# A change to a kernel

A Trainium2 kernel in raw Bass. Each change is traced through the code before it is run; then its result is given, and at the end why.

## The inputs

From the reference program:

~~~python
D_MODEL = 1024
BATCH = 1
SEQ = 512
DEPTH = 1
HEAD_DIM = 64
N_HEADS_SB = 8
N_HEADS_FOX = 8
D_SB = N_HEADS_SB * HEAD_DIM
D_FOX = N_HEADS_FOX * HEAD_DIM
D_FF = 2816
CONV_WIDTH = 3
Q_BLOCK = 128
LN_EPS = 1e-5
DEEPNORM_ALPHA = (2.0 * DEPTH) ** 0.25
DEEPNORM_BETA = (8.0 * DEPTH) ** -0.25
FORGET_BIAS_MEAN = 3.0
SPLIT_SIZES = (D_SB, D_SB, D_SB, D_FOX, D_FOX, D_FOX, N_HEADS_FOX, D_MODEL, D_MODEL)
SPLIT_POINTS = tuple(int(v) for v in np.cumsum(SPLIT_SIZES)[:-1])
N_IN = int(sum(SPLIT_SIZES))
kernel_name = 'hybrid_stickbreak_fox_convglu_deepnorm'
_drawn_inputs = setup_inputs
def setup_inputs(seed: int = 0) -> dict:
    key = jax.random.key(seed)
    ks = jax.random.split(key, 16)
    f32 = jnp.float32
    x = jax.random.normal(ks[0], (BATCH, SEQ, D_MODEL), f32)
    col_scale = np.ones((N_IN,), np.float32)
    bounds = (0,) + SPLIT_POINTS + (N_IN,)
    for idx in (2, 5):
        col_scale[bounds[idx]:bounds[idx + 1]] = DEEPNORM_BETA
    bias_offset = np.zeros((N_IN,), np.float32)
    bias_offset[bounds[6]:bounds[7]] = FORGET_BIAS_MEAN
    w_in = jax.random.normal(ks[1], (DEPTH, D_MODEL, N_IN), f32) * D_MODEL ** -0.5 * jnp.asarray(col_scale)
    b_in = 0.02 * jax.random.normal(ks[2], (DEPTH, N_IN), f32) + jnp.asarray(bias_offset)
    w_proj_sb = jax.random.normal(ks[3], (DEPTH, D_SB, D_MODEL), f32) * D_SB ** -0.5 * DEEPNORM_BETA
    w_proj_fox = jax.random.normal(ks[4], (DEPTH, D_FOX, D_MODEL), f32) * D_FOX ** -0.5 * DEEPNORM_BETA
    w_out = jax.random.normal(ks[5], (DEPTH, D_MODEL, D_MODEL), f32) * D_MODEL ** -0.5 * DEEPNORM_BETA
    ln1_g = 1.0 + 0.02 * jax.random.normal(ks[6], (DEPTH, D_MODEL), f32)
    ln1_b = 0.02 * jax.random.normal(ks[7], (DEPTH, D_MODEL), f32)
    w_up = jax.random.normal(ks[8], (DEPTH, D_MODEL, 2 * D_FF), f32) * D_MODEL ** -0.5
    w_conv = jax.random.normal(ks[9], (DEPTH, CONV_WIDTH, D_FF), f32) * CONV_WIDTH ** -0.5
    b_conv = 0.02 * jax.random.normal(ks[10], (DEPTH, D_FF), f32)
    w_down = jax.random.normal(ks[11], (DEPTH, D_FF, D_MODEL), f32) * D_FF ** -0.5 * DEEPNORM_BETA
    ln2_g = 1.0 + 0.02 * jax.random.normal(ks[12], (DEPTH, D_MODEL), f32)
    ln2_b = 0.02 * jax.random.normal(ks[13], (DEPTH, D_MODEL), f32)
    return {'x': x, 'w_in': w_in, 'b_in': b_in, 'w_proj_sb': w_proj_sb,
            'w_proj_fox': w_proj_fox, 'w_out': w_out, 'ln1_g': ln1_g, 'ln1_b': ln1_b,
            'w_up': w_up, 'w_conv': w_conv, 'b_conv': b_conv, 'w_down': w_down,
            'ln2_g': ln2_g, 'ln2_b': ln2_b}
def setup_inputs(seed=0):
    import zlib
    import numpy as np
    out = dict(_drawn_inputs(seed))
    spreads = {}
    factors = {'ln1_b': 2.741, 'b_conv': 8.0, 'ln2_g': 2.892, 'ln2_b': 2.747}
    for name, (base, spread) in spreads.items():
        noise = np.random.default_rng([zlib.crc32(name.encode()), seed]).standard_normal(out[name].shape)
        drawn = base * np.exp(spread * noise) if base else spread * noise
        out[name] = __import__('jax').numpy.asarray(drawn.astype(out[name].dtype))
    for name, factor in factors.items():
        out[name] = (out[name] * factor).astype(out[name].dtype)
    return out
~~~

## The kernel

This version passes the check below. Parts that the changes do not touch are left out, as marked.

~~~python
import concourse.bass as bass
from concourse import mybir
from contextlib import ExitStack
P = 128
D_MODEL = 1024
SEQ = 512
HEAD_DIM = 64
D_SB = 512
D_FOX = 512
N_FORGET = 8
D_FF = 2816
CONV_WIDTH = 3
LN_EPS = 1e-5
ALPHA = 2.0 ** 0.25
KB = D_MODEL // P
SB = SEQ // P
FB = D_FF // P
PAIRS = D_SB // P
HALVES = 2 * PAIRS
NG = 2 * KB
BIG = 1e30
N_F = KB
N_QK0 = N_F + 1
N_PAIR = N_QK0 + 4
N_LAST = N_PAIR + 8 * (PAIRS - 1)
N_MERGE = N_LAST + 4
N_UP = N_MERGE + 2 * KB
N_DOWN = N_UP + 2 * FB
N_BLOCKS = N_DOWN + FB
# ... lines 30 to 32 left out
COL_G = COL_QK + 4 * PAIRS
COL_F = COL_G + NG
COL_CW = COL_F + 1
COL_CB = COL_CW + CONV_WIDTH * FB
COL_SEL = COL_CB + FB
# ... lines 38 to 41 left out
FLAT = 1280
def layer(nc, xT, x_tok, w_stream, cols, rows, square, out):
# ... lines 44 to 46 left out
    K = 1024
# ... lines 48 to 56 left out
    xT_hi = at("xT_hi", [P, KB, SEQ], f32r, area_x)
    xT_lo = at("xT_lo", [P, KB, SEQ], f32r, area_x + 16 * K)
    mT_hi = at("mT_hi", [P, KB, SEQ], f32r, area_x)
    mT_lo = at("mT_lo", [P, KB, SEQ], f32r, area_x + 16 * K)
    a_hi = at("a_hi", [P, W_SLOTS, SEQ], f32r, area_x)
    a_lo = at("a_lo", [P, W_SLOTS, SEQ], f32r, area_x + 8 * K)
    oT_hi = at("oT_hi", [P, KB, SEQ], f32r, area_o)
    oT_lo = at("oT_lo", [P, KB, SEQ], f32r, area_o + 16 * K)
    x1T_hi = at("x1T_hi", [P, KB, SEQ], f32r, area_o)
    x1T_lo = at("x1T_lo", [P, KB, SEQ], f32r, area_o + 16 * K)
    xT_raw = at("xT_raw", [P, KB, SEQ], f32, area_g)
    f_e = at("f_e", [P, SEQ], f32, area_g + 16 * K)
    f_min = at("f_min", [P, SEQ], f32, area_g + 18 * K)
    f_log = at("f_log", [P, SEQ], f32, area_g + 20 * K)
    f_zero = at("f_zero", [P, SEQ], f32, area_g + 22 * K)
    f_cum = at("f_cum", [P, SEQ], f32, area_g + 24 * K)
    f_hi = at("f_hi", [P, SEQ], f32r, area_g + 26 * K)
    f_lo = at("f_lo", [P, SEQ], f32r, area_g + 28 * K)
    f_tmp = at("f_tmp", [P, SEQ], f32, area_g + 30 * K)
    g_all = at("g_all", [P, NG, SEQ], f32, area_g)
# ... lines 77 to 79 left out
    qk_hi = at("qk_hi", [P, 4, SEQ], f32r, area_a + 16 * K)
    qk_lo = at("qk_lo", [P, 4, SEQ], f32r, area_a + 24 * K)
    qk_t = at("qk_t", [P, 2, SEQ], f32, area_a + 32 * K)
# ... lines 83 to 85 left out
    sb_lo = at("sb_lo", [P, FLAT], f32r, area_a + 44 * K)
    sb_hi = at("sb_hi", [P, FLAT], f32r, area_a + 49 * K)
    fx_p = at("fx_p", [P, FLAT], f32, area_a + 54 * K)
    fx_hi = at("fx_hi", [P, FLAT], f32r, area_a + 54 * K)
    fx_lo = at("fx_lo", [P, FLAT], f32r, area_a + 59 * K)
    f_rhs = at("f_rhs", [P, SEQ], f32r, area_a + 64 * K)
    f_sel = at("f_sel", [P, SEQ], f32r, area_a + 66 * K)
# ... lines 93 to 96 left out
    mg_t = at("mg_t", [P, 2, SEQ], f32, area_a + 64 * K)
    aT = at("aT", [P, FB, SEQ], f32, area_a)
    conv = at("conv", [P, 2, SEQ], f32, area_a + 44 * K)
    gelu = at("gelu", [P, 2, SEQ], f32, area_a + 48 * K)
    f_lhs = at("f_lhs", [P, SEQ], f32, area_c)
# ... lines 102 to 108 left out
    q_bias = at("q_bias", [P, 4 * PAIRS], f32, small)
    fx_nmax = at("fx_nmax", [P, SB], f32, small + 64)
    fx_sum = at("fx_sum", [P, SB], f32, small + 96)
    fx_rec = at("fx_rec", [P, SB], f32, small + 128)
    bn_parts = at("bn_parts", [P, 2, 6], f32, small + 160)
    bn_mv = at("bn_mv", [P, 2], f32, small + 224)
    ln_var = at("ln_var", [P, 1], f32, small + 256)
    ln_log = at("ln_log", [P, 1], f32, small + 288)
    ln_r0 = at("ln_r0", [P, 1], f32, small + 320)
    ln_nt = at("ln_nt", [P, 1], f32, small + 352)
    ln_r = at("ln_r", [P, 1], f32, small + 384)
# ... lines 120 to 127 stand in the diff
            return ps[:, 512 * i:512 * (i + 1)]
        SB_PS, FX_PS = 0, 3 * 512
        def sem(name):
            return ctx.enter_context(nc.semaphore(name))
        raw_in = [sem(f"raw_in{i}") for i in range(W_SLOTS)]
        x_in = [sem(f"x_in{k}") for k in range(KB)]
        const_in, vb_in, row_in = sem("const_in"), sem("vb_in"), sem("row_in")
        tok_in = [sem(f"tok_in{s}") for s in range(SB)]
        stored = sem("stored")
        hi_ready, lo_ready = sem("hi_ready"), sem("lo_ready")
        block_done = sem("block_done")
        xhi_ready, xlo_ready = sem("xhi_ready"), sem("xlo_ready")
        const_ready = sem("const_ready")
        v_ready = sem("v_ready")
        f_absed, f_exped, f_lned = sem("f_absed"), sem("f_exped"), sem("f_lned")
        f_mined, f_logged, f_cumed = sem("f_mined"), sem("f_logged"), sem("f_cumed")
        f_split, f_lo_done, f_part, f_ready = sem("f_split"), sem("f_lo_done"), sem("f_part"), sem("f_ready")
        block_read = sem("block_read")
        qk_biased, qk_hi_done, qk_split = sem("qk_biased"), sem("qk_hi_done"), sem("qk_split")
        v_hi_done, v_split = sem("v_hi_done"), sem("v_split")
        sel_ready = sem("sel_ready")
        sb_scored, sb_summed, sb_mixed = sem("sb_scored"), sem("sb_summed"), sem("sb_mixed")
        sb_absed, sb_exped, sb_lned, sb_weighed = (sem("sb_absed"), sem("sb_exped"), sem("sb_lned"),
                                                   sem("sb_weighed"))
        sb_soft, sb_soft_hi, sb_soft_split = sem("sb_soft"), sem("sb_soft_hi"), sem("sb_soft_split")
        sb_w_hi, sb_w_split = sem("sb_w_hi"), sem("sb_w_split")
        fx_scored, fx_turned, fx_mixed = sem("fx_scored"), sem("fx_turned"), sem("fx_mixed")
        fx_maxed, fx_exped, fx_inverted, fx_normed = (sem("fx_maxed"), sem("fx_exped"), sem("fx_inverted"),
                                                      sem("fx_normed"))
        fx_w_hi, fx_w_split = sem("fx_w_hi"), sem("fx_w_split")
# ... lines 158 to 164 stand in the diff
                                                                sem("ln_halved"), sem("ln_scale"))
        ln_normed, ln_gained, ln_done = sem("ln_normed"), sem("ln_gained"), sem("ln_done")
        x1_turned, x1_hi_done, x1_split = sem("x1_turned"), sem("x1_hi_done"), sem("x1_split")
        cv_biased, cv_one, cv_done, gelu_done = sem("cv_biased"), sem("cv_one"), sem("cv_done"), sem("gelu_done")
        act_ready, a_hi_done, a_split = sem("act_ready"), sem("a_hi_done"), sem("a_split")
        USED_PAIRS = N_MERGE
# ... lines 171 to 176 stand in the diff
            def load(n, slot):
                sp.dma_start(w_raw[:, slot, :], w_stream[ds(n, 1), :, :].rearrange("o p c -> p (o c)")
                             if not isinstance(n, int) else w_stream[n, :, :]).then_inc(raw_in[slot], 16)
            def load_x(k):
                sp.dma_start(xT_raw[:, k, :], xT[k, :, :]).then_inc(x_in[k], 16)
            for k in range(W_SLOTS):
# ... lines 183 to 186 left out
            sp.dma_start(col[:], cols).then_inc(const_in, 16)
            sp.dma_start(ident[:], square[:, 0, :]).then_inc(const_in, 16)
            sp.dma_start(sq_raw[:], square).then_inc(const_in, 16)
            sp.dma_start(vb_row[:], rows[0, :].partition_broadcast(P)).then_inc(vb_in, 16)
            with sp.Fori(0, (N_LAST + 3 - W_SLOTS) // 4) as i:
                for j in range(4):
                    sp.wait_ge(block_done, 4 * i + (j + 1))
                    load(4 * i + (4 + j), j)
            for n in range(N_LAST + 3, N_MERGE + 3):
                sp.wait_ge(block_done, n - 3)
                load(n, n % 4)
            sp.wait_ge(block_done, N_MERGE)
            load(N_MERGE + 3, (N_MERGE + 3) % 4)
            with sp.Fori(0, 3) as i:
                for j in range(2):
                    sp.wait_ge(block_done, 2 * i + (USED_PAIRS + 1 + j))
                    load(4 * i + (N_MERGE + 4 + 2 * j), (N_MERGE + 2 * j) % 4)
                    sp.wait_ge(lo_ready, 4 * i + (N_MERGE + 2 + 2 * j))
                    load(4 * i + (N_MERGE + 5 + 2 * j), (N_MERGE + 1 + 2 * j) % 4)
            for j in range(2):
                sp.wait_ge(block_done, USED_MERGE - 1 + j)
# ... lines 208 to 214 stand in the diff
                    for r in range(4):
                        sp.dma_start(ln_rows[:, r, :], rows[1 + r, :].partition_broadcast(P)).then_inc(row_in, 16)
            with sp.Fori(0, (N_BLOCKS - N_UP - 4) // 4) as i:
                for j in range(4):
                    sp.wait_ge(block_done, 4 * i + (USED_MERGE + 1 + j))
                    load(4 * i + (N_UP + 4 + j), (N_UP + j) % 4)
            for n in range(N_UP + 4 + (N_BLOCKS - N_UP - 4) // 4 * 4, N_BLOCKS):
                sp.wait_ge(block_done, n - W_SLOTS - UP_LAG + 1)
                load(n, n % 4)
            for s in range(SB):
                sp.wait_ge(ln_done, SB + s + 1)
                sp.dma_start(out[P * s:P * (s + 1), :], x1[:, s, :]).then_inc(stored, 16)
            sp.wait_ge(stored, 16 * SB)
# ... lines 228 to 253 left out
        def _(act):
# ... lines 255 to 258 left out
            def arrived(n, slot, turn):
                act.wait_ge(raw_in[slot], turn * 16 + 16)
            def high(n, slot, turn, used):
                arrived(n, slot, turn)
# ... lines 263 to 282 left out
            def read_qk(pair, j, bank_, done, free):
                act.wait_ge(block_done, done)
                if free is not None:
                    act.wait_ge(qk_split, free)
                bias = (q_bias if j % 2 == 0 else col)[:, ds(pair * 4 + j, 1)]
                nc.scalar.activation(qk_t[:, j % 2, :], bank(bank_), ACT.Identity, bias=bias,
                                     scale=HEAD_DIM ** -0.5 if j % 2 == 0 else 1.0).then_inc(block_read, 1)
            act.wait_ge(const_ready, 1)
            for j in range(4):
                high_in_order(N_QK0 + j + 3)
                read_qk(0, j, 6 + j % 2, N_QK0 + j + 1, j - 1 if j >= 2 else None)
            def read_block(pair, place, blocks, n):
                kind, index, bank_ = blocks[place]
                if kind == "gate":
                    act.wait_ge(block_done, n + 1)
                    nc.scalar.activation(g_all[:, ds(index, 1), :].rearrange("p o c -> p (o c)"), bank(bank_),
                                         ACT.Identity, bias=col[:, ds(COL_G + index, 1)]).then_inc(block_read, 1)
                else:
                    read_qk(pair + 1, index, bank_, n + 1, (pair + 1) * 4 + (index - 1))
# ... lines 302 to 308 stand in the diff
                nc.scalar.activation(sb_t[:], sb_t[:], ACT.Exp, scale=-1.0).then_inc(sb_exped, 1)
                act.wait_ge(sb_exped, h + 1)
                nc.scalar.activation(sb_t[:], sb_t[:], ACT.Ln, bias=1.0).then_inc(sb_lned, 1)
# ... lines 312 to 318 stand in the diff
                    nc.scalar.activation(fx_p[:, off:off + width], ps[:, FX_PS + off:FX_PS + off + width], ACT.Exp,
                                         bias=fx_nmax[:, r:r + 1],
                                         accum_out=fx_sum[:, r:r + 1]).then_inc(fx_exped, 1)
                if 1 in blocks:
                    highs(1)
                    read_block(pair, 1, blocks, at_place[1])
                act.wait_ge(sb_summed, h + 1)
                nc.scalar.activation(sb_t[:], ps[:, SB_PS:SB_PS + FLAT], ACT.Exp).then_inc(sb_weighed, 1)
                if 2 in blocks:
                    highs(2)
                    read_block(pair, 2, blocks, at_place[2])
                act.wait_ge(fx_turned, h + 1)
                nc.scalar.activation(fx_hi[:], ps[:, FX_PS:FX_PS + FLAT], ACT.Copy).then_inc(fx_w_hi, 1)
                if 3 in blocks:
# ... lines 333 to 342 stand in the diff
                    def highs(place, n0=n0, e=e):
                        m = N_PAIR + 4 * e + place + 3
                        high(None, m % 4, pair * 2 + m // 4, pair * 8 + (m - 3))
                    half(pair, e, loop_blocks(pair)[e], n0, highs)
            for e in range(2):
                def highs(place, e=e):
                    n = N_LAST + 2 * e + (place // 2) + 3
                    if n <= N_MERGE:
# ... lines 351 to 358 stand in the diff
                        gate = g_all[:, ds(2 * i + (j + KB * b), 1), :].rearrange("p o c -> p (o c)")
                        nc.scalar.activation(gate, gate, ACT.Sigmoid).then_inc(gated, 1)
                    m = N_MERGE + 1 + 2 * j
                    arrived(None, m % 4, i + m // 4)
                    nc.scalar.activation(wout_hi[:, ds(2 * i + j, 1), :].rearrange("p o c -> p (o c)"),
                                         w_raw[:, m % 4, :], ACT.Copy).then_inc(hi_ready, 1)
# ... lines 365 to 383 left out
            x1_high(SB - 1)
            table(SET_GELU)
            with act.Fori(0, FB // 2) as i:
                for j in range(2):
                    f = 2 * i + j
                    for g in range(2):
# ... lines 390 to 396 stand in the diff
                                         ).then_inc(cv_biased, 1)
                    act.wait_ge(cv_done, f + 1)
# ... lines 399 to 405 stand in the diff
            a_high(0, 0)
            a_high(1, 1)
            for f in range(2):
                a_high(f + 2, f + 2)
                n = N_DOWN + f + 3
                high(n, n % 4, n // 4, n - W_SLOTS - UP_LAG + 1)
            with act.Fori(0, (FB - RESIDENT - 2) // 4) as i:
# ... lines 413 to 417 left out
            for f in range(FB - RESIDENT, FB):
                if f + 2 < FB:
# ... lines 420 to 426 left out
        def _(dve):
            def split_lo(out_lo, whole, part_hi):
                return nc.vector.tensor_tensor(out_lo, whole, plain(part_hi), ALU.subtract)
            for k in range(KB):
                dve.wait_ge(xhi_ready, k + 1)
                split_lo(xT_lo[:, k, :], xT_raw[:, k, :], xT_hi[:, k, :]).then_inc(xlo_ready, 1)
            dve.wait_ge(const_in, 48)
            nc.vector.tensor_scalar(q_bias[:], col[:, COL_QK:COL_QK + 4 * PAIRS], HEAD_DIM ** -0.5, None,
# ... lines 435 to 458 left out
            split_lo(f_lo[:], f_cum[:], f_hi[:]).then_inc(f_lo_done, 1)
            dve.wait_ge(f_lo_done, 1)
            for k, (side, c0) in enumerate(((f_rhs, COL_SEL), (f_lhs, COL_SEL + 3))):
                if k:
                    dve.wait_ge(f_ready, k)
                nc.vector.tensor_scalar(f_tmp[:], plain(f_lo[:]), col[:, c0 + 1:c0 + 2], col[:, c0 + 2:c0 + 3],
                                        ALU.mult, ALU.add).then_inc(f_part, 1)
                dve.wait_ge(f_part, k + 1)
# ... lines 467 to 491 stand in the diff
                        nc.vector.tensor_copy(v_hi[:, b, :, :], v_pair).then_inc(v_hi_done, 1)
                        dve.wait_ge(v_hi_done, pair * 2 + (b + 1))
                        split_lo(v_lo[:, b, :, :], v_pair, v_hi[:, b, :, :]).then_inc(v_split, 1)
                dve.wait_ge(sb_lned, h + 1)
                nc.vector.scalar_tensor_tensor(sb_t[:], ps[:, SB_PS:SB_PS + FLAT], 0.0, sb_t[:], ALU.max,
                                               ALU.add).then_inc(sb_soft, 1)
                dve.wait_ge(sb_soft, h + 1)
# ... lines 499 to 514 stand in the diff
                    off, width = FX_OFF[r], P * (r + 1)
# ... lines 516 to 532 stand in the diff
                    where = (rows_, ds(pair + PAIRS * b, 1))
                    last = split_lo(oT_lo[where].rearrange("p o c -> p (o c)"),
# ... lines 535 to 559 stand in the diff
                                                ALU.mult).then_inc(done, 1)
                    dve.wait_ge(mg_a, d + 1)
                    dve.wait_ge(mg_b, d + 1)
                    nc.vector.tensor_tensor(mg_t[:, 0, :], mg_t[:, 0, :], mg_t[:, 1, :], ALU.add).then_inc(mg_sum, 1)
                    dve.wait_ge(mg_sum, d + 1)
                    m_hi = mT_hi[:, ds(d, 1), :].rearrange("p o c -> p (o c)")
                    nc.vector.tensor_copy(m_hi, mg_t[:, 0, :]).then_inc(mg_hi, 1)
# ... lines 567 to 574 stand in the diff
                    nc.vector.scalar_tensor_tensor(part, part, ALPHA, bank(banks[half_]), ALU.mult,
                                                   ALU.add).then_inc(ln_added, 1)
                for half_ in range(2):
                    dve.wait_ge(ln_added, 2 * k + half_ + 1)
                    nc.vector.bn_stats(bn_parts[:, half_, :],
                                       x1[:, s, 512 * half_:512 * (half_ + 1)]).then_inc(ln_stated, 1)
# ... lines 581 to 599 left out
            def x1_low(s):
                for half_ in range(2):
                    dve.wait_ge(x1_hi_done, 2 * s + half_ + 1)
                    where = (slice(None), slice(4 * half_, 4 * half_ + 4), slice(P * s, P * (s + 1)))
                    split_lo(x1T_lo[where], bank(2 * s + half_).rearrange("p (k c) -> p k c", c=P),
                             x1T_hi[where]).then_inc(x1_split, 1)
            dve.wait_ge(row_in, 64)
            for s in range(SB):
                dve.wait_ge(tok_in[s], 16)
                dve.wait_ge(out_done, s + 1)
                layer_norm(s, s, (2 * s, 2 * s + 1), 0, 1)
                if s > 0:
# ... lines 612 to 618 stand in the diff
                    for t, (before, after) in ((1, (cv_biased, cv_one)), (2, (cv_one, cv_done))):
                        dve.wait_ge(before, f + 1)
                        nc.vector.scalar_tensor_tensor(
                            conv[:, j, t:SEQ], ps[:, 512 * 2 * j:512 * (2 * j + 1) - t],
                            col[:, ds(f * CONV_WIDTH + (COL_CW + CONV_WIDTH - 1 - t), 1)], conv[:, j, t:SEQ],
                            ALU.mult, ALU.add).then_inc(after, 1)
                    dve.wait_ge(gelu_done, f + 1)
# ... lines 626 to 633 stand in the diff
                         a_hi[:, slot, :]).then_inc(a_split, 1)
            for f in range(2):
                a_low(f, f)
            with dve.Fori(0, (FB - 2) // 4) as i:
                for j in range(4):
                    a_low(4 * i + (j + 2), (j + 2) % 4)
# ... lines 640 to 643 left out
        def _(pe):
# ... lines 645 to 652 left out
            def column_block(n, slot, bank_):
                weight_ready(n)
                for k in range(KB):
                    w = (slice(None), slot, slice(P * k, P * (k + 1)))
                    last = split_product(bank(bank_), w_hi[w], w_lo[w], xT_hi[:, k, :], xT_lo[:, k, :],
                                         k == 0, k == KB - 1)
                last.then_inc(block_done, 1)
# ... lines 660 to 667 left out
                last.then_inc(block_done, 1)
            pe.wait_ge(v_ready, 1)
            column_block(N_F, N_F % 4, 0)
            for j in range(4):
                if j < 2:
                    pe.wait_ge(v_ready, 2 + j)
# ... lines 674 to 681 stand in the diff
                    if place not in blocks:
                        return
# ... lines 684 to 697 stand in the diff
                for k_part, q_part, first in ((qk_hi, qk_hi, True), (qk_hi, qk_lo, False), (qk_lo, qk_hi, False)):
                    for r in (0, 1, 2, 3):
                        o = SB_PS + SB_OFF[r]
                        product(ps[:, o:o + P * (SB - r)], k_part[hd, 1, P * r:P * (r + 1)],
                                q_part[hd, 0, P * r:SEQ], start=first and r < 3)
                for r in range(SB):
                    o = SB_PS + SB_OFF[r]
                    last = product(ps[:, o:o + P], ident_bf[:], mask_bf[:, 0, :])
# ... lines 706 to 712 stand in the diff
                    product(ps[:, o:o + width], f_sel[:, P * r:P * (r + 1)], f_rhs[:, 0:width], start=r > 0)
                for q_part, k_part in ((qk_hi, qk_hi), (qk_hi, qk_lo), (qk_lo, qk_hi)):
                    for r in (3, 2, 1, 0):
                        o, width = FX_PS + FX_OFF[r], P * (r + 1)
                        product(ps[:, o:o + width], q_part[hd, 2, P * r:P * (r + 1)], k_part[hd, 3, 0:width])
                for r in range(SB):
                    o = FX_PS + FX_OFF[r] + P * r
                    last = product(ps[:, o:o + P], ident_bf[:], mask_bf[:, 1, :])
                last.then_inc(fx_scored, 1)
                fill(1)
                pe.wait_ge(sb_soft_split, h + 1)
                for part in (sb_hi, sb_lo):
                    for r in range(SB):
                        o = SB_OFF[r]
                        product(ps[:, SB_PS + o:SB_PS + o + P * (SB - r)], neg_tri[:], part[:, o:o + P * (SB - r)])
                for part in (sb_hi, sb_lo):
                    for r in range(SB - 1):
                        for r2 in range(r + 1, SB):
                            o, o2, width = SB_OFF[r] + P * (r2 - r), SB_OFF[r2], P * (SB - r2)
# ... lines 732 to 738 stand in the diff
                        last = nc.tensor.transpose(ps[:, o:o + P], fx_p[:, FX_OFF[r] + P * c:FX_OFF[r] + P * (c + 1)],
                                                   ident[:])
# ... lines 741 to 749 stand in the diff
                        span = (slice(None), slice(o, o + P * (SB - r)))
# ... lines 751 to 769 stand in the diff
                                             oT_lo[:, k, :], k % PAIRS == 0, k % PAIRS == PAIRS - 1)
                    last.then_inc(block_done, 1)
            def turn(s):
                pe.wait_ge(ln_done, s + 1)
                for k in range(KB):
# ... lines 775 to 781 stand in the diff
                    for k in range(KB):
                        ms = (slice(None), k, slice(P * s, P * (s + 1)))
                        ws = (slice(None), k, slice(512 * half_, 512 * (half_ + 1)))
                        last = split_product(bank(2 * s + half_), mT_hi[ms], mT_lo[ms], wout_hi[ws], wout_lo[ws],
                                             k == 0, k == KB - 1)
                last.then_inc(out_done, 1)
                if s > 0:
                    turn(s - 1)
            turn(SB - 1)
# ... lines 791 to 797 stand in the diff
                        for k in range(KB):
                            w = (slice(None), m % 4, slice(P * k, P * (k + 1)))
                            last = split_product(bank(2 * j + g), w_hi[w], w_lo[w], x1T_hi[:, k, :],
                                                 x1T_lo[:, k, :], k == 0, k == KB - 1)
                        last.then_inc(block_done, 1)
            def down(s, f, slot_a, slot_w):
                for half_ in range(2):
                    as_ = (slice(None), slot_a, slice(P * s, P * (s + 1)))
                    ws = (slice(None), slot_w, slice(512 * half_, 512 * (half_ + 1)))
                    last = split_product(bank(DOWN_BANKS[s][half_]), a_hi[as_], a_lo[as_], w_hi[ws], w_lo[ws],
                                         isinstance(f, int) and f == 0, isinstance(f, int) and f == FB - 1)
                return last
            def down_block(f, slot_a, slot_w):
                pe.wait_ge(a_split, f + 1)
# ... lines 812 to 818 stand in the diff
                down_block(f, f, (N_DOWN + f) % 4)
            with pe.Fori(0, (FB - RESIDENT - 2) // 4) as i:
                for j in range(4):
                    down_block(4 * i + (j + 2), (j + 2) % 4, (N_DOWN + 2 + j) % 4)
            pe.wait_ge(a_split, FB)
            weight_ready(N_BLOCKS - 1)
            for s in range(SB):
                for f in range(FB - RESIDENT, FB):
# ... lines 827 to 832 left out
def loop_blocks(pair):
    gates = {pl: ("gate", pair * 4 + pl, 6 + pl % 2) for pl in range(4)}
    next_qk = {pl: ("qk", pl, 6 + pl % 2) for pl in range(4)}
    return gates, next_qk
LAST_BLOCKS = [{0: ("gate", NG - 4 + 2 * e, 6), 2: ("gate", NG - 3 + 2 * e, 7)} for e in range(2)]
def kernel(x, w_in, b_in, w_proj_sb, w_proj_fox, w_out, ln1_g, ln1_b, w_up, w_conv, b_conv, w_down, ln2_g, ln2_b):
# ... lines 839 to 852 left out
    qk = lambda p: [columns(w_in, c + P * p) for c in (q_sb, k_sb, q_fx, k_fx)]
    gate = lambda g: columns(w_in, g0 + P * g)
    stream += qk(0)
    for p in range(PAIRS - 1):
        stream += [gate(4 * p + j) for j in range(4)] + qk(p + 1)
# ... lines 858 to 860 left out
    for f in range(FB):
        stream += [columns(w_up, P * f), columns(w_up, D_FF + P * f)]
    stream += [w_down[P * f:P * (f + 1)] for f in range(FB)]
# ... lines 864 to 870 left out
    vectors = [b_in[c + P * p:c + P * (p + 1)] for p in range(PAIRS) for c in (q_sb, k_sb, q_fx, k_fx)]
    vectors += [b_in[g0 + P * g:g0 + P * (g + 1)] for g in range(NG)]
    vectors += [b_in[f0:f0 + N_FORGET][head_of]]
    vectors += [w_conv[t, P * f:P * (f + 1)] for f in range(FB) for t in range(CONV_WIDTH)]
    vectors += [b_conv[P * f:P * (f + 1)] for f in range(FB)]
# ... lines 876 to 881 left out
    arrays = {"xT_in": x2.T.reshape(KB, P, SEQ), "x_tok_in": x2, "w_stream_in": np.stack(stream), "cols_in": cols,
# ... lines 883 to 887 left out
    out = nc.dram_tensor("out_dram", (SEQ, D_MODEL), mybir.dt.float32, kind="ExternalOutput").ap()
    layer(nc, *args, out)
    result = run_bass_kernel_spmd(nc, [arrays], core_ids=[0])
    return result.results[0]["out_dram"].reshape(1, SEQ, D_MODEL)
~~~

## The check

Each version is built for the chip and then run in the instruction-level simulator with its race detector on. The run must end, and the outputs must be finite and agree with the reference within bounds. A version can fail by a data race, a semaphore race, a deadlock, NaN or inf, wrong values, a read of memory that it has not written, or a refusal by the build. The simulator fills memory that was never written with NaN and refuses most reads of bytes that still belong to an earlier tile.

## Change 1, to the kernel above

~~~diff
--- before.py
+++ after.py
@@ -120,8 +120,6 @@
     assert COL_MASK + N_FORGET == N_COLS and 4 * N_COLS <= 576
     def plain(ap):
         return ap.bitcast(f32)
-    def q(ap):
-        return ap
     with ExitStack() as ctx:
         ps = ctx.enter_context(nc.psum_tensor("ps", [P, 8 * 512], f32))
         def bank(i):
@@ -158,7 +156,6 @@
         o_hi_done, o_split = [sem("sb_o_hi"), sem("fx_o_hi")], [sem("sb_o_split"), sem("fx_o_split")]
         gated = sem("gated")
         mg_a, mg_b, mg_sum, mg_hi, merged = sem("mg_a"), sem("mg_b"), sem("mg_sum"), sem("mg_hi"), sem("merged")
-        merge_bank_free, up_bank_free = sem("merge_bank_free"), sem("up_bank_free")
         out_done = sem("out_done")
         ln_added, ln_stated, ln_aggred, ln_vared = sem("ln_added"), sem("ln_stated"), sem("ln_aggred"), sem("ln_vared")
         ln_logged, ln_rooted, ln_newton, ln_halved, ln_scale = (sem("ln_logged"), sem("ln_rooted"), sem("ln_newton"),
@@ -171,6 +168,9 @@
         USED_MERGE = USED_PAIRS + KB
         USED_UP = USED_MERGE + 2 * FB
         UP_LAG = N_UP - USED_MERGE
+        FREE = 1
+        FREE_MERGE = 4
+        FREE_ACT = 2
         block = ctx.enter_context(nc.Block())
         @block.sync
         def _(sp):
@@ -208,7 +208,7 @@
                 load(N_UP + 2 * j, (N_UP + 2 * j) % 4)
                 sp.wait_ge(lo_ready, N_UP - 2 + 2 * j)
                 load(N_UP + 1 + 2 * j, (N_UP + 1 + 2 * j) % 4)
-            sp.wait_ge(merged, KB)
+            sp.wait_ge(merged, KB + FREE_MERGE)
             for s in range(SB):
                 sp.dma_start(x1[:, s, :], x_tok[P * s:P * (s + 1), :]).then_inc(tok_in[s], 16)
                 if s == 0:
@@ -302,7 +302,7 @@
             def half(pair, e, blocks, n0, highs):
                 h = pair * 2 + e
                 at_place = {pl: n0 + k for k, pl in enumerate(sorted(blocks))}
-                act.wait_ge(sb_mixed, h)
+                act.wait_ge(sb_mixed, h + FREE)
                 act.wait_ge(sb_scored, h + 1)
                 nc.scalar.activation(sb_t[:], ps[:, SB_PS:SB_PS + FLAT], ACT.Abs).then_inc(sb_absed, 1)
                 act.wait_ge(sb_absed, h + 1)
@@ -312,7 +312,7 @@
                 if 0 in blocks:
                     highs(0)
                     read_block(pair, 0, blocks, at_place[0])
-                act.wait_ge(fx_mixed, h)
+                act.wait_ge(fx_mixed, h + FREE)
                 act.wait_ge(fx_maxed, h * SB + SB)
                 for r in range(SB):
                     off, width = FX_OFF[r], P * (r + 1)
@@ -333,10 +333,12 @@
                     highs(3)
                     read_block(pair, 3, blocks, at_place[3])
                 for b, mixed in ((0, sb_mixed), (1, fx_mixed)):
-                    act.wait_ge(mixed, h + 1)
+                    act.wait_ge(mixed, h + FREE + 1)
                     rows_ = slice(HEAD_DIM * e, HEAD_DIM * (e + 1))
                     nc.scalar.activation(oT_hi[rows_, ds(pair + PAIRS * b, 1), :].rearrange("p o c -> p (o c)"),
                                          ps[rows_, 512 * (6 + b):512 * (7 + b)], ACT.Copy).then_inc(o_hi_done[b], 1)
+            act.sem_inc(sb_weighed, FREE)
+            act.sem_inc(fx_exped, FREE * SB)
             with act.Fori(0, PAIRS - 1) as pair:
                 for e in range(2):
                     n0 = pair * 8 + (N_PAIR + 4 * e)
@@ -351,8 +353,8 @@
                         high_in_order(n)
                 half(PAIRS - 1, e, LAST_BLOCKS[e], N_LAST + 2 * e, highs)
             table(SET_SIGMOID)
-            act.wait_ge(sb_mixed, HALVES)
-            act.wait_ge(fx_mixed, HALVES)
+            act.wait_ge(sb_mixed, HALVES + FREE)
+            act.wait_ge(fx_mixed, HALVES + FREE)
             with act.Fori(0, KB // 2) as i:
                 for j in range(2):
                     for b in range(2):
@@ -390,7 +392,7 @@
                         m = N_UP + 2 * j + g + 3
                         high(None, m % 4, i + m // 4, 4 * i + (m - W_SLOTS - UP_LAG + 1))
                     act.wait_ge(block_done, 4 * i + (USED_MERGE + 2 * j + 1))
-                    act.wait_ge(up_bank_free, f + 1)
+                    act.wait_ge(act_ready, f + 1)
                     nc.scalar.activation(conv[:, j, :], bank(2 * j), ACT.Identity,
                                          bias=col[:, ds(COL_CB + f, 1)],
                                          scale=col[:, ds(f * CONV_WIDTH + (COL_CW + CONV_WIDTH - 1), 1)]
@@ -399,7 +401,7 @@
                     nc.scalar.activation(gelu[:, j, :], conv[:, j, :], ACT.Gelu).then_inc(gelu_done, 1)
             table(SET_LN_EXP)
             def a_high(f, slot):
-                act.wait_ge(act_ready, f + 1)
+                act.wait_ge(act_ready, f + (FREE_ACT + 1))
                 act.wait_ge(block_done, f + (USED_UP - W_SLOTS + 1))
                 nc.scalar.activation(a_hi[:, slot, :], aT[:, ds(f, 1), :].rearrange("p o c -> p (o c)"),
                                      ACT.Copy).then_inc(a_hi_done, 1)
@@ -467,25 +469,27 @@
                 nc.vector.scalar_tensor_tensor(side[:], plain(f_hi[:]), col[:, c0:c0 + 1], f_tmp[:], ALU.mult,
                                                ALU.add).then_inc(f_ready, 1)
             dve.wait_ge(f_ready, 2)
-            def split_qk(j, m):
-                dve.wait_ge(qk_hi_done, m)
-                dve.wait_ge(block_read, READ_OF_QK(m, j))
+            def split_qk(j, m, read):
+                dve.wait_ge(block_read, read)
                 nc.vector.tensor_copy(qk_hi[:, j, :], qk_t[:, j % 2, :]).then_inc(qk_hi_done, 1)
                 dve.wait_ge(qk_hi_done, m + 1)
                 split_lo(qk_lo[:, j, :], qk_t[:, j % 2, :], qk_hi[:, j, :]).then_inc(qk_split, 1)
-            def READ_OF_QK(m, j):
-                return m + 1 if isinstance(m, int) else read_of(m, j)
-            read_of = None
             for j in range(4):
-                split_qk(j, j)
-            def half(pair, e, qk, gate_reads):
+                split_qk(j, j, j + 1)
+            def split_next(pair, j):
+                if j < 2:
+                    dve.wait_ge(sb_scored, pair * 2 + 2)
+                else:
+                    dve.wait_ge(fx_scored, pair * 2 + (2 + FREE))
+                split_qk(j, pair * 4 + (4 + j), pair * 8 + (4 + 4 + j + 1))
+            def half(pair, e, qk):
                 h = pair * 2 + e
-                dve.wait_ge(fx_scored, h)
+                dve.wait_ge(fx_scored, h + FREE)
                 nc.vector.tensor_scalar(f_sel[:], f_lhs[:], col[:, ds(COL_MASK + h, 1)], None,
                                         ALU.mult).then_inc(sel_ready, 1)
                 if e == 0:
-                    dve.wait_ge(sb_mixed, h)
-                    dve.wait_ge(fx_mixed, h)
+                    dve.wait_ge(sb_mixed, h + FREE)
+                    dve.wait_ge(fx_mixed, h + FREE)
                     for b in range(2):
                         dve.wait_ge(v_ready, 2 * SB)
                         v_pair = v_all[:, :, ds(pair * P + D_SB * b, P)]
@@ -499,16 +503,16 @@
                 nc.vector.tensor_copy(sb_hi[:], sb_t[:]).then_inc(sb_soft_hi, 1)
                 dve.wait_ge(sb_soft_hi, h + 1)
                 split_lo(sb_lo[:], sb_t[:], sb_hi[:]).then_inc(sb_soft_split, 1)
-                dve.wait_ge(fx_scored, h + 1)
-                dve.wait_ge(fx_exped, h * SB)
+                dve.wait_ge(fx_scored, h + FREE + 1)
+                dve.wait_ge(fx_exped, h * SB + FREE * SB)
                 for r in range(SB):
                     off, width = FX_OFF[r], P * (r + 1)
                     nc.vector.tensor_reduce(fx_nmax[:, r:r + 1], ps[:, FX_PS + off:FX_PS + off + width], AX.X,
                                             ALU.max, negate=True).then_inc(fx_maxed, 1)
                 if qk:
-                    split_qk_at(pair, 0)
-                dve.wait_ge(fx_exped, h * SB + SB)
-                dve.wait_ge(fx_normed, h * SB)
+                    split_next(pair, 0)
+                dve.wait_ge(fx_exped, h * SB + (FREE + 1) * SB)
+                dve.wait_ge(fx_normed, h * SB + FREE * SB)
                 nc.vector.reciprocal(fx_rec[:], fx_sum[:]).then_inc(fx_inverted, 1)
                 dve.wait_ge(fx_inverted, h + 1)
                 for r in range(SB):
@@ -516,17 +520,17 @@
                     nc.vector.tensor_scalar(fx_p[:, off:off + width], fx_p[:, off:off + width],
                                             fx_rec[:, r:r + 1], None, ALU.mult).then_inc(fx_normed, 1)
                 if qk:
-                    split_qk_at(pair, 1)
-                dve.wait_ge(sb_weighed, h + 1)
+                    split_next(pair, 1)
+                dve.wait_ge(sb_weighed, h + FREE + 1)
                 nc.vector.tensor_copy(sb_hi[:], sb_t[:]).then_inc(sb_w_hi, 1)
                 dve.wait_ge(sb_w_hi, h + 1)
                 split_lo(sb_lo[:], sb_t[:], sb_hi[:]).then_inc(sb_w_split, 1)
                 if qk:
-                    split_qk_at(pair, 2)
+                    split_next(pair, 2)
                 dve.wait_ge(fx_w_hi, h + 1)
                 split_lo(fx_lo[:], ps[:, FX_PS:FX_PS + FLAT], fx_hi[:]).then_inc(fx_w_split, 1)
                 if qk:
-                    split_qk_at(pair, 3)
+                    split_next(pair, 3)
                 for b in range(2):
                     dve.wait_ge(o_hi_done[b], h + 1)
                     rows_ = slice(HEAD_DIM * e, HEAD_DIM * (e + 1))
@@ -535,25 +539,24 @@
                                     ps[rows_, 512 * (6 + b):512 * (7 + b)],
                                     oT_hi[where].rearrange("p o c -> p (o c)"))
                     last.then_inc(o_split[b], 1)
-            def split_qk_at(pair, j):
-                m = pair * 4 + (4 + j)
-                dve.wait_ge(block_read, pair * 8 + (4 + 4 + j + 1))
-                dve.wait_ge(sb_scored if j < 2 else fx_scored, pair * 2 + 2)
-                nc.vector.tensor_copy(qk_hi[:, j, :], qk_t[:, j % 2, :]).then_inc(qk_hi_done, 1)
-                dve.wait_ge(qk_hi_done, m + 1)
-                split_lo(qk_lo[:, j, :], qk_t[:, j % 2, :], qk_hi[:, j, :]).then_inc(qk_split, 1)
+            dve.sem_inc(fx_normed, FREE * SB)
+            dve.sem_inc(fx_w_split, FREE)
+            dve.sem_inc(o_split[0], FREE)
+            dve.sem_inc(o_split[1], FREE)
             with dve.Fori(0, PAIRS - 1) as pair:
                 for e in range(2):
-                    half(pair, e, e == 1, None)
+                    half(pair, e, e == 1)
             for e in range(2):
-                half(PAIRS - 1, e, False, None)
-            dve.wait_ge(o_split[1], HALVES)
-            nc.vector.memset(fx_rec[:], 0.0).then_inc(merge_bank_free, 4)
+                half(PAIRS - 1, e, False)
+            dve.wait_ge(o_split[0], HALVES + FREE)
+            dve.wait_ge(o_split[1], HALVES + FREE)
+            dve.sem_inc(merged, FREE_MERGE)
             with dve.Fori(0, 2) as i:
                 for j in range(4):
                     d = 4 * i + j
                     dve.wait_ge(block_done, d + (USED_PAIRS + 1))
                     dve.wait_ge(gated, d * 2 + 2)
+                    dve.wait_ge(merged, d + FREE_MERGE)
                     for b, done in ((0, mg_a), (1, mg_b)):
                         nc.vector.tensor_tensor(mg_t[:, b, :], bank(MERGE_BANKS[j] + b),
                                                 g_all[:, ds(d + KB * b, 1), :].rearrange("p o c -> p (o c)"),
@@ -567,8 +570,6 @@
                     dve.wait_ge(mg_hi, d + 1)
                     split_lo(mT_lo[:, ds(d, 1), :].rearrange("p o c -> p (o c)"), mg_t[:, 0, :],
                              m_hi).then_inc(merged, 1)
-                    dve.wait_ge(merged, d + 1)
-                    nc.vector.memset(fx_rec[:], 0.0).then_inc(merge_bank_free, 1)
             def layer_norm(s, k, banks, gain, shift):
                 for half_ in range(2):
                     part = x1[:, s, 512 * half_:512 * (half_ + 1)]
@@ -612,7 +613,7 @@
                     x1_low(s - 1)
             x1_low(SB - 1)
             dve.wait_ge(x1_split, 2 * SB)
-            nc.vector.memset(fx_rec[:], 0.0).then_inc(up_bank_free, 2)
+            dve.sem_inc(act_ready, FREE_ACT)
             with dve.Fori(0, FB // 2) as i:
                 for j in range(2):
                     f = 2 * i + j
@@ -626,8 +627,6 @@
                     dve.wait_ge(block_done, 4 * i + (USED_MERGE + 2 * j + 2))
                     nc.vector.tensor_tensor(aT[:, ds(f, 1), :].rearrange("p o c -> p (o c)"), bank(2 * j + 1),
                                             gelu[:, j, :], ALU.mult).then_inc(act_ready, 1)
-                    dve.wait_ge(act_ready, f + 1)
-                    nc.vector.memset(fx_rec[:], 0.0).then_inc(up_bank_free, 1)
             def a_low(f, slot):
                 dve.wait_ge(a_hi_done, f + 1)
                 split_lo(a_lo[:, slot, :], aT[:, ds(f, 1), :].rearrange("p o c -> p (o c)"),
@@ -674,8 +673,10 @@
                 else:
                     pe.wait_ge(block_read, j - 1)
                 column_block(N_QK0 + j, (N_QK0 + j) % 4, 6 + j % 2)
-            def half(pair, e, blocks, n0, b0):
+            def half(pair, e, blocks, turn, first):
                 h = pair * 2 + e
+                n0 = turn + first
+                b0 = turn + (first - N_QK0)
                 hd = slice(HEAD_DIM * e, HEAD_DIM * (e + 1))
                 order = sorted(blocks)
                 def fill(place):
@@ -684,14 +685,13 @@
                     k = order.index(place)
                     bank_ = blocks[place][2]
                     if k < 2:
-                        pe.wait_ge(o_split[bank_ - 6], h)
+                        pe.wait_ge(o_split[bank_ - 6], h + FREE)
                         pe.wait_ge(block_read, 3 + bank_ - 6)
                     else:
                         pe.wait_ge(block_read, b0 + (k - 1))
-                    m = FILL_SLOT0 + k
-                    column_block(n0 + k, m % 4, bank_)
+                    column_block(n0 + k, (first + k) % 4, bank_)
                 pe.wait_ge(qk_split, pair * 4 + 2)
-                pe.wait_ge(sb_weighed, h)
+                pe.wait_ge(sb_weighed, h + FREE)
                 pe.wait_ge(v_ready, 2 * SB)
                 pe.wait_ge(f_mined, 1)
                 pe.wait_ge(f_absed, 1)
@@ -706,7 +706,7 @@
                 last.then_inc(sb_scored, 1)
                 fill(0)
                 pe.wait_ge(qk_split, pair * 4 + 4)
-                pe.wait_ge(fx_w_split, h)
+                pe.wait_ge(fx_w_split, h + FREE)
                 pe.wait_ge(sel_ready, h + 1)
                 for r in (3, 2, 1, 0):
                     o, width = FX_PS + FX_OFF[r], P * (r + 1)
@@ -732,7 +732,7 @@
                             last = product(ps[:, SB_PS + o:SB_PS + o + width], neg_one[:], part[:, o2:o2 + width])
                 last.then_inc(sb_summed, 1)
                 fill(2)
-                pe.wait_ge(fx_normed, h * SB + SB)
+                pe.wait_ge(fx_normed, h * SB + (FREE + 1) * SB)
                 for r in range(SB):
                     for c in range(r + 1):
                         o = FX_PS + SB_OFF[c] + P * (r - c)
@@ -741,9 +741,9 @@
                 last.then_inc(fx_turned, 1)
                 fill(3)
                 pe.wait_ge(v_split, pair * 2 + 2)
-                for b, split, hi, lo, mixed in ((0, sb_w_split, sb_hi, sb_lo, sb_mixed),
-                                                (1, fx_w_split, fx_hi, fx_lo, fx_mixed)):
-                    pe.wait_ge(split, h + 1)
+                for b, split, ready, hi, lo, mixed in ((0, sb_w_split, h + 1, sb_hi, sb_lo, sb_mixed),
+                                                       (1, fx_w_split, h + FREE + 1, fx_hi, fx_lo, fx_mixed)):
+                    pe.wait_ge(split, ready)
                     pe.wait_ge(block_read, b0 + (len(order) - 1 + b))
                     for r in range(SB):
                         o = SB_OFF[r]
@@ -751,19 +751,20 @@
                         last = split_product(ps[:, 512 * (6 + b) + P * r:512 * (7 + b)], v_hi[:, b, r, :],
                                              v_lo[:, b, r, :], hi[span], lo[span], r == 0, r == SB - 1)
                     last.then_inc(mixed, 1)
+            pe.sem_inc(sb_mixed, FREE)
+            pe.sem_inc(fx_mixed, FREE)
+            pe.sem_inc(fx_scored, FREE)
             with pe.Fori(0, PAIRS - 1) as pair:
                 for e in range(2):
-                    FILL_SLOT0 = N_PAIR + 4 * e
-                    half(pair, e, loop_blocks(pair)[e], pair * 8 + (N_PAIR + 4 * e), pair * 8 + (4 + 4 * e))
+                    half(pair, e, loop_blocks(pair)[e], pair * 8, N_PAIR + 4 * e)
             for e in range(2):
-                FILL_SLOT0 = N_LAST + 2 * e
-                half(PAIRS - 1, e, LAST_BLOCKS[e], N_LAST + 2 * e, N_LAST - N_QK0 + 2 * e)
-            pe.wait_ge(o_split[0], HALVES)
-            pe.wait_ge(o_split[1], HALVES)
+                half(PAIRS - 1, e, LAST_BLOCKS[e], 0, N_LAST + 2 * e)
+            pe.wait_ge(o_split[0], HALVES + FREE)
+            pe.wait_ge(o_split[1], HALVES + FREE)
             with pe.Fori(0, 2) as i:
                 for j in range(4):
                     weight_ready(8 * i + (N_MERGE + 2 * j))
-                    pe.wait_ge(merge_bank_free, 4 * i + (j + 1))
+                    pe.wait_ge(merged, 4 * i + (j + 1))
                     for k in range(KB):
                         w = (slice(None), (N_MERGE + 2 * j) % 4, slice(P * k, P * (k + 1)))
                         last = split_product(bank(MERGE_BANKS[j] + k // PAIRS), w_hi[w], w_lo[w], oT_hi[:, k, :],
@@ -775,7 +776,7 @@
                     last = nc.tensor.transpose(bank(2 * s + k // 4)[:, P * (k % 4):P * (k % 4 + 1)],
                                                x1[:, s, P * k:P * (k + 1)], ident[:])
                 last.then_inc(x1_turned, 1)
-            pe.wait_ge(merged, KB)
+            pe.wait_ge(merged, KB + FREE_MERGE)
             weight_ready(N_UP - 1)
             for s in range(SB):
                 for half_ in range(2):
@@ -791,7 +792,7 @@
             pe.wait_ge(x1_split, 2 * SB)
             with pe.Fori(0, FB // 2) as i:
                 for j in range(2):
-                    pe.wait_ge(up_bank_free, 2 * i + (j + 1))
+                    pe.wait_ge(act_ready, 2 * i + (j + 1))
                     for g in range(2):
                         m = N_UP + 2 * j + g
                         weight_ready(4 * i + m)
@@ -812,7 +813,7 @@
                 weight_ready(f + N_DOWN)
                 for s in range(SB):
                     if isinstance(f, int) and f == 0 and s >= 2:
-                        pe.wait_ge(up_bank_free, FB - 2 + s + 1)
+                        pe.wait_ge(act_ready, FREE_ACT + FB - 2 + s - 1)
                     last = down(s, f, slot_a, slot_w)
                 last.then_inc(block_done, 1)
             for f in range(2):
~~~

### Trace

1. Hunks in order.
- `q(ap)` is removed; so are `merge_bank_free` and `up_bank_free`. `FREE = 1`, `FREE_MERGE = 4` and `FREE_ACT = 2` arrive.
- SP waits for `merged` at `KB + FREE_MERGE`.
- ACT: `sb_mixed` and `fx_mixed` waits shift by 1; `act.sem_inc` adds 1 to `sb_weighed` and 4 to `fx_exped`; the conv write waits on `act_ready`; `a_high` shifts by 2.
- DVE: `split_qk` takes its read count and `split_next` replaces `split_qk_at`. Waits on `fx_scored`, the mixed pair, `fx_exped`, `fx_normed` and `sb_weighed` shift. Four `sem_inc` calls come before the pair loop, one on `merged` and one on `act_ready` later. Four memsets of `fx_rec` go, with the waits before two of them.
- PE: `half` takes `turn, first`; waits shift; `sem_inc` raises `sb_mixed`, `fx_mixed` and `fx_scored`; merge, up and down waits change semaphore.

2. Is every wait on a raised semaphore shifted? HALVES = 8.
- `sb_mixed`, raised by PE: ACT waits `h + FREE`, `h + FREE + 1` and `HALVES + FREE`; DVE waits `h + FREE`. At h=0 these are 1 and 2; at h=7, 8 and 9; final total 9.
- `fx_mixed` has the same list.
- `fx_scored`: DVE waits h+1 before writing `f_sel`, h+2 before the max, and `pair * 2 + (2 + FREE)` in `split_next`. At pair=0, e=1 the last is 3, which is two real scorings plus 1, as the old count of 2 meant.
- `sb_scored` is not raised; its waits h+1 and `pair * 2 + 2` stay unshifted. The pair is consistent.

3. ACT's two. `sb_weighed`: PE waits h+1 before new scores and DVE waits h+2 before the weight split. At h=0 PE passes on the seed, and DVE needs the first real Exp. `fx_exped`: seed 4; DVE waits 4h+4 before overwriting `fx_nmax`, then 4h+8 before the reciprocal. For h=3 that is 16 and 20: 12 and 16 real Exps. Both match the old numbers.

4. DVE's four. `fx_normed`: seed 4; DVE waits 4h+4 before rewriting `fx_rec`, PE waits 4h+8 before transposing. `fx_w_split`: PE waits h+1 before FX scores and, in the mixing tuple, `h + FREE + 1`. The tuple gives `sb_w_split`, which has no seed, plain h+1. `o_split[b]`: fills wait h+1, the ends 9. At h=7 the last split makes 9. No printed wait on these lacks its shift.

5. Can a standalone increment be reordered with an engine-attached one? The PSUM page warns that a sequencer-only increment does not wait for earlier engine work. Each of the seven loop seeds is issued before its semaphore's first attached increment in the same queue, so it fires before those instructions are even dispatched. The warning concerns earlier work, and here no earlier instruction feeds that semaphore. A threshold therefore has only one set of increments that can meet it.

6. Does a seed fire over work still in flight? The old first waits were at 0, so nothing was protected there by these counts. For `dve.sem_inc(merged, FREE_MERGE)` the old memset stood behind `o_split[1]`. Now both `o_split` waits at 9 precede it, and PE also has both at 9 before its merge products. The FX and SB PSUM reads are closed as well: `sb_w_split` at 8 and `fx_w_split` at 9 lie before the last mixing on PE.

7. Merge loop. PE waits `merged >= 4 * i + (j + 1)`. For d=0..3 that is 1..4, met by the seed in one step. For d=4 it is 5, the first merge finished, when `MERGE_BANKS[0]` returns. For d=7 it is 8, four merges done. DVE used to wait for d+1 after each split; now `dve.wait_ge(merged, d + FREE_MERGE)` comes before the next writes to `mg_t`. At d=1 it needs 5, so split 0 has finished reading `mg_t[:, 0, :]`. At d=7 it needs 11. End value 12; SP and PE wait `KB + FREE_MERGE` = 12. After the last d no wait remains on DVE, but `layer_norm` waits on `tok_in` and `out_done`, and both follow `merged` at 12.

8. Up loop seed. It comes after `dve.wait_ge(x1_split, 2 * SB)`, i.e. 8, so every DVE read of the turned banks is complete. PE waits the same. The seed thus promises nothing beyond finished work.

9. Up loop counts. PE and ACT wait f+1 on `act_ready`: f=0 and 1 are met by seed 2; f=2 needs 3, the gate product of f=0, the last reader of `bank(1)` and `gelu[:, 0, :]`. `bank(0)` was read earlier in the same DVE chain, through `cv_done` and then the Gelu. For f=21 the count is 22: product 19 done, and j=1 was last used by 19. The removed per-trip DVE wait guarded only the memset; `conv[:, j]` is rewritten by ACT behind `act_ready`.

10. Down. `a_high(f)` waits f+3: f=0 means the first product, f=21 gives 24, the final value. PE at f=0: s=2 waits 2+22-2+1 = 23, s=3 waits 24. The old form gave 22-2+2+1 = 23 and 24. `a_low` reads `aT` behind `a_hi_done`, which follows `act_ready` through ACT. The RAW is closed.

11. `split_qk`. The dropped wait `qk_hi_done >= m` was already implied by the previous call's wait at m+1. The first four calls wait `block_read` 1..4 as before. In `split_next`, pair=2, j=3: m = 19, read = 16+8+4 = 28, equal to the old expression. The scoring wait precedes the read wait instead of following it; both must pass either way, so no cycle can arise from the swap. ACT's `read_qk` still waits on `qk_split` before reusing `qk_t[:, j % 2]`.

12. PE `half` arguments. `N_PAIR - N_QK0` = 4, so b0 = 8·pair + 4 + 4e, as before. The tail has turn 0, first `N_LAST + 2e`, giving `N_LAST - N_QK0 + 2e`. Slot `(first + k) % 4` equals the former `FILL_SLOT0 + k`, and `pair * 8` does not alter it modulo 4.

13. Start-up deadlock? PE seeds after its initial column blocks; those need ACT's `block_read`, not DVE's pair loop. ACT and DVE seeds likewise precede their loops. DVE needs `qk_split` inputs from those same blocks, and none of this prologue waits on a seeded semaphore. Nothing circular appears.

14. Removed names: no printed line calls `q(...)`, `read_of`, `split_qk_at` or either removed semaphore. Lines 645 to 652, the weight helpers and the other omitted parts cannot be checked for these names or for unshifted waits. The Trainium skill does not say how the builder treats `sem_inc`; nothing printed makes it illegal.

15. Weighing: all printed producers and consumers agree under the offsets. The riskiest new access is the rewrite of `mg_t` without the old trailing wait, closed by `dve.wait_ge(merged, d + FREE_MERGE)`. Next is the seeded `act_ready`, closed by the wait on `x1_split`. The remaining risk lies in unprinted lines and in how the detector judges standalone increments. The forecast is a pass.

Verdict before the run: it passes the check (chance of passing: 88 in 100).

### Result

The version failed with a data race.

~~~text
RaceCondition: Single-core race (core 0)
READ(w_lo_50) without proper synchronization with prior op WRITE(w_raw_49) that updates raw_in0 to 80, but this READ only waited on raw_in0 >= 64. The prior op is SDMA packets on HWDGE queue of SP (qSPDynamicHW) engines 0,1,2,3,4,5,6,7,8,9,10,11,12,13,14,15 (#28 on engine 0).
Prior Instruction I-149 :  SP DMACopy out=[dt.float32@w_raw_49_set:[[4096, 128], [1, 1024]], R64[SP_bcreg0_lo:SP_bcreg0_hi]] in=[dt.float32@w_stream_in_set:R[SP_tmp_147][[1024, 128], [1, 1024]], R64[SP_bcreg0_lo:SP_bcreg0_hi]] queue=qSPDynamicHW mode=Copy oob_is_err=True cce_op=AluOpType.bypass single_packet=False ant_dge_precooked=True  update:S[raw_in0]+=16
Current Instruction I-2393 :  PE Matmult out=[dt.float32@ps_set+3072:[[4096, 128], [1, 512]]] in=[dt.float32r@xT_hi_52_set:[[4096, 128], [1, 512]], dt.float32r@w_lo_50_set:[[4096, 128], [1, 128]]] start_tensor_calc=False stop_tensor_calc=False tile_size=(128, 128) tile_position=(0, 0) 
~~~

## Trying a fix

The PE matmul reads w_lo slot 0, k = 0, into bank 6 (ps offset 3072 = 6 * 512). Its wait reached only 64 on raw_in0; SP's write to w_raw slot 0 takes it to 80, the fifth load, n = 16. Every printed column_block on bank 6 has an odd n, so none belongs in slot 0. In PE's half, `for k_part, q_part, first in (...)` rebinds the new parameter `first` and leaves it False. fill, called afterwards, evaluates `(first + k) % 4` as k: fill(0) for n = 13 takes slot 0 instead of 1. n0 and b0 were computed earlier and stay right. Likely w_lo shares w_raw's bytes. The repair can keep the parameter intact until the last fill; renaming the loop variable at its two uses does so for all fills. No other rebinding of it is printed in half.

~~~diff
--- before.py
+++ after.py
@@ -696,9 +696,9 @@
                 pe.wait_ge(f_mined, 1)
                 pe.wait_ge(f_absed, 1)
-                for k_part, q_part, first in ((qk_hi, qk_hi, True), (qk_hi, qk_lo, False), (qk_lo, qk_hi, False)):
+                for k_part, q_part, opening in ((qk_hi, qk_hi, True), (qk_hi, qk_lo, False), (qk_lo, qk_hi, False)):
                     for r in (0, 1, 2, 3):
                         o = SB_PS + SB_OFF[r]
                         product(ps[:, o:o + P * (SB - r)], k_part[hd, 1, P * r:P * (r + 1)],
-                                q_part[hd, 0, P * r:SEQ], start=first and r < 3)
+                                q_part[hd, 0, P * r:SEQ], start=opening and r < 3)
                 for r in range(SB):
                     o = SB_PS + SB_OFF[r]
~~~

With the name kept, the loop fills take slots 1, 2, 3, 0 and the tail fills 1, 2 and then 3, 0, matching the loads and weight waits of their blocks. The start flags of the score products are unchanged, and no count or space moves. The remaining risk is a fault hidden behind this early race, in a seeded count, an unprinted wait or the detector's view of the standalone increments. The printed thresholds agree, so a pass is likely. Chance of passing: 88 in 100.

The patched version passed the check.

The pass bears out that the overwritten `first` caused the reported race; the patched version was not run on a chip. The patch cures the fault and gives up neither an overlap nor a part of the change. Renaming the parameter of `half` and its uses, or fixing the slot base before the loop, would also do. The message pairs a read of `w_lo` with a write of `w_raw`, which supports that the two share bytes; the lines that place them are left out.

## Why change 1 failed

The deciding rule is Python scoping, read from the code: a nested function sees its enclosing local as it stands at the call. The separate name `FILL_SLOT0` protected the earlier kernel. A chip would be harmed: the fill multiplies by another block's weights on every schedule, and the Trainium skill's page "DMA: Bandwidth & Descriptors" orders a load's data only through its full semaphore count.

The trace in hindsight. Step 12 went wrong: "Slot `(first + k) % 4` equals the former `FILL_SLOT0 + k`". It checked the call arguments and assumed that `first` still held them when `fill` executed, although the loop that rebinds it is printed between the signature and `fill(0)`. In the tail the intended starts are slots 1 and 3, and both become 0.

Step 14 looked for removed names but not for a new name colliding with an old one. Step 15's statement that all printed producers and consumers agree therefore fails, and so does its statement that the remaining risk lies in unprinted lines and in the detector, because the fault stands in printed lines. Step 5 also miscounts: nine seeds stand before the pair loops, two on ACT, four on DVE and three on PE, not seven. Step 11 also miscalculates: for pair=2, j=3, `pair * 4 + (4 + j)` is 15, not 19; the expression is the same in the old code, so nothing follows from the slip. The offset arithmetic on the seeded semaphores stands, and the patched version keeps it unchanged.

To carry over. When a change adds a parameter or another local that a nested function reads later, search the enclosing function for any loop or assignment that rebinds that name, and evaluate the closure with the value at its call.
